# A change to a kernel

A Trainium2 kernel in raw Bass. Each change is traced through the code before it is run; then its result is given, and at the end why.

## The inputs

From the reference program:

~~~python
D_MODEL = 1024
BATCH = 1
SEQ = 1024
DEPTH = 1
DEC_BATCH = 1
DEC_SEQ = 32
PAST_LEN = 1024
CHUNK = 64
Q_BLOCK = 128
HEAD_DIM = 64
FOX_HEADS = 8
DSA_HEADS = 8
DSA_KV_HEADS = 2
IDX_HEADS = 4
IDX_DIM = 64
IDX_TOPK_MAX = 256
ROPE_THETA = 500000.0
ROT_DIM = HEAD_DIM // 4
FOX_WIDTH = FOX_HEADS * HEAD_DIM
DSA_WIDTH = DSA_HEADS * HEAD_DIM
DSA_KV_WIDTH = DSA_KV_HEADS * HEAD_DIM
MIX_WIDTH = FOX_WIDTH + DSA_WIDTH
D_FF = -(-8 * D_MODEL // (3 * 256)) * 256
ALPHA = (2 * DEPTH) ** 0.25
BETA = (8 * DEPTH) ** -0.25
LN_EPS = 1e-5
FORGET_BIAS_INIT = 3.0
IN_SIZES = (FOX_WIDTH, FOX_WIDTH, FOX_WIDTH, FOX_HEADS,
            DSA_WIDTH, DSA_KV_WIDTH, DSA_KV_WIDTH, IDX_HEADS * IDX_DIM, IDX_DIM, IDX_HEADS)
IN_WIDTH = sum(IN_SIZES)
IN_VALUE_PARTS = (2, 6)
kernel_name = "fox_dsa_hybrid_stream_step"
_drawn_inputs = setup_inputs
def setup_inputs(seed: int = 0) -> dict:
    key = jax.random.key(seed)
    ks = jax.random.split(key, 20)
    f32 = jnp.float32
    n = lambda k, s: jax.random.normal(k, s, f32)
    x_prompt = n(ks[0], (BATCH, SEQ, D_MODEL))
    x_sample = n(ks[1], (DEC_BATCH, DEC_SEQ, D_MODEL))
    cache_fox_k = n(ks[2], (DEPTH, DEC_BATCH, PAST_LEN, FOX_HEADS, HEAD_DIM))
    cache_fox_v = n(ks[3], (DEPTH, DEC_BATCH, PAST_LEN, FOX_HEADS, HEAD_DIM)) * BETA
    cache_fox_logf = jax.nn.log_sigmoid(FORGET_BIAS_INIT + n(ks[4], (DEPTH, DEC_BATCH, PAST_LEN, FOX_HEADS)))
    cache_dsa_k = n(ks[5], (DEPTH, DEC_BATCH, PAST_LEN, DSA_KV_HEADS, HEAD_DIM))
    cache_dsa_v = n(ks[6], (DEPTH, DEC_BATCH, PAST_LEN, DSA_KV_HEADS, HEAD_DIM)) * BETA
    cache_idx_k = n(ks[7], (DEPTH, DEC_BATCH, PAST_LEN, IDX_DIM))
    col_scale = jnp.concatenate([jnp.full((sz,), BETA if i in IN_VALUE_PARTS else 1.0, f32)
                                 for i, sz in enumerate(IN_SIZES)])
    w_in = n(ks[8], (DEPTH, D_MODEL, IN_WIDTH)) * D_MODEL ** -0.5 * col_scale
    b_forget = FORGET_BIAS_INIT + 0.5 * n(ks[9], (DEPTH, FOX_HEADS))
    w_out = n(ks[10], (DEPTH, MIX_WIDTH, D_MODEL)) * MIX_WIDTH ** -0.5 * BETA
    ln1_g = 1.0 + 0.05 * n(ks[11], (DEPTH, D_MODEL))
    ln1_b = 0.02 * n(ks[12], (DEPTH, D_MODEL))
    w_gate = n(ks[13], (DEPTH, D_MODEL, D_FF)) * D_MODEL ** -0.5
    w_up = n(ks[14], (DEPTH, D_MODEL, D_FF)) * D_MODEL ** -0.5 * BETA
    w_down = n(ks[15], (DEPTH, D_FF, D_MODEL)) * D_FF ** -0.5 * BETA
    ln2_g = 1.0 + 0.05 * n(ks[16], (DEPTH, D_MODEL))
    ln2_b = 0.02 * n(ks[17], (DEPTH, D_MODEL))
    return {"x_prompt": x_prompt, "x_sample": x_sample,
            "cache_fox_k": cache_fox_k, "cache_fox_v": cache_fox_v, "cache_fox_logf": cache_fox_logf,
            "cache_dsa_k": cache_dsa_k, "cache_dsa_v": cache_dsa_v, "cache_idx_k": cache_idx_k,
            "w_in": w_in, "b_forget": b_forget, "w_out": w_out, "ln1_g": ln1_g, "ln1_b": ln1_b,
            "w_gate": w_gate, "w_up": w_up, "w_down": w_down, "ln2_g": ln2_g, "ln2_b": ln2_b}
def setup_inputs(seed=0):
    import zlib
    import numpy as np
    out = dict(_drawn_inputs(seed))
    spreads = {}
    factors = {'cache_fox_k': 2.694,
     'cache_fox_logf': 8.0,
     'cache_dsa_k': 3.407,
     'cache_idx_k': 3.069,
     'ln1_b': 2.841,
     'ln2_b': 2.88}
    for name, (base, spread) in spreads.items():
        noise = np.random.default_rng([zlib.crc32(name.encode()), seed]).standard_normal(out[name].shape)
        drawn = base * np.exp(spread * noise) if base else spread * noise
        out[name] = __import__('jax').numpy.asarray(drawn.astype(out[name].dtype))
    for name, factor in factors.items():
        out[name] = (out[name] * factor).astype(out[name].dtype)
    return out
~~~

## The kernel

This version passes the check below. Parts that the changes do not touch are left out, as marked.

~~~python
import concourse.bass as bass
from concourse import mybir
F32 = mybir.dt.float32
F32R = mybir.dt.float32r
BF16 = mybir.dt.bfloat16
FP16 = mybir.dt.float16
I32 = mybir.dt.int32
I8 = mybir.dt.int8
I16 = mybir.dt.int16
U16 = mybir.dt.uint16
ALU = mybir.AluOpType
ACT = mybir.ActivationFunctionType
P = 128
D = 1024
KD = D // P
SEQ, NEW, PAST = 1024, 32, 1024
ROWS = SEQ + NEW
# ... lines 18 to 26 left out
D_FF = -(-8 * D // (3 * 256)) * 256
# ... lines 28 to 50 left out
NSEG = len(SEG)
# ... lines 52 to 58 left out
def f32(ap):
    return ap.bitcast(F32)
class Places:
    def __init__(self, nc, start, end):
        self.nc, self.at, self.end = nc, start, end
# ... lines 64 to 71 left out
def build(nc, d):
# ... lines 73 to 101 left out
    c["loaded"] = [nc.alloc_semaphore(f"loaded{i}") for i in range(NT + 1)]
    c["loaded_at"] = [0] * (NT + 1)
    d["down_a"] = nc.dram_tensor("down_a", (7, NB, P, 4 * P), F32, kind="Internal").ap()
    d["down_w"] = nc.dram_tensor("down_w", (4, NB, P, 4 * P), F32, kind="Internal").ap()
    d["kept"] = nc.dram_tensor("kept_rows", (4, P, D), F32, kind="Internal").ap()
# ... lines 107 to 113 stand in the diff
    dsa(nc, d, c)
    c["loaded_at"] = [x + (48, 48, 48, 32, 32, 16, 16, 16, 16)[i] for i, x in enumerate(c["loaded_at"])]
    mix_and_ffn(nc, d, c)
IX = (IDX_H + 1) * HD
# ... lines 118 to 121 left out
          ("fk", [(C_FK, 256)], True), ("fk", [(C_FK + 256, 256)], True),
          ("fq", [(C_FQ, 256)], True), ("fq", [(C_FQ + 256, 256)], True)]
NG = len(GROUPS)
FK = [g[0] for g in GROUPS].index("fk")
# ... lines 126 to 131 stand in the diff
for _g, (_name, _, _tr) in enumerate(GROUPS):
    if _tr:
        UNITS += [(_g, _m, _c) for _m in range(2) for _c in range(NCH)]
    else:
# ... lines 136 to 141 left out
def stack_even(sp, c, c_, to):
    lower, upper, cols = slice(0, HD), slice(HD, P), slice(0, SEQ)
# ... lines 144 to 146 left out
    for part in (lower, upper):
        sp.dma_start(f32(k_hi[part, cols]), f32(c["kT_hi"][lower, c_, cols])).then_inc(c["stacked_even"], 16)
        sp.dma_start(f32(k_lo[part, cols]), f32(c["kT_lo"][lower, c_, cols])).then_inc(c["stacked_even"], 16)
def stack_odd(sp, c, c_):
    lower, upper, cols = slice(0, HD), slice(HD, P), slice(0, SEQ)
    for to, of in (("qT_hi", "qT_lo"), ("kT_hi", "kT_hi"), ("kT_lo", "kT_lo")):
        sp.dma_start(f32(c[to][lower, c_, cols]), f32(c[of][upper, c_, cols])).then_inc(c["stacked_odd"], 16)
def project(nc, d, c):
    from contextlib import ExitStack
    with ExitStack() as ctx:
        def sem(name):
            return ctx.enter_context(nc.semaphore(name))
        tr, rest, end = c["t_region"], c["rest"], c["end"]
        pl = Places(nc, rest, end)
        x_hi = pl("x_hi", [P, KD, ROWS], F32R)
        x_lo = pl("x_lo", [P, KD, ROWS], F32R)
        first = Places(nc, pl.at, pl.at + 4 * KD * 256)
# ... lines 164 to 176 left out
        x_raw = a("x_raw", [P, KD, ROWS], F32)
# ... lines 178 to 187 left out
        w0_raw = b("w0_raw", [P, KD, width(0)], F32)
        w0_hi = b("w0_hi", [P, KD, width(0)], F32R)
        w0_lo = b("w0_lo", [P, KD, width(0)], F32R)
# ... lines 191 to 204 left out
        want = pl("want", [P, NSEG], F32)
# ... lines 206 to 209 left out
        most = pl("most", [P, NSEG], F32)
# ... lines 211 to 215 left out
        pj = ctx.enter_context(nc.psum_tensor("pj", [P, 2, 512], F32))
        pi = ctx.enter_context(nc.psum_tensor("pi", [P, 6 * 512], F32))
        allowed, lowered, offset = (pi[:, c0:c0 + NSEG] for c0 in (1024, 1032, 1040))
        x_loaded, loaded_at = c["loaded"], c["loaded_at"]
        x_hi_done, x_lo_done = sem("x_hi_done"), sem("x_lo_done")
        w0_loaded, w_loaded, w_hi_done, w_lo_done = sem("w0_loaded"), sem("w_loaded"), sem("w_hi_done"), sem("w_lo_done")
# ... lines 222 to 230 left out
        step = sem("step")
# ... lines 232 to 239 left out
        x_rows = d["xT"].rearrange("(k p) n -> k p n", p=P)
# ... lines 241 to 261 left out
        def ranks(j):
# ... lines 263 to 265 left out
            return pi[0:SEG[j][2], at:at + SEG[j][3]]
        def junk(j):
            rows, L = SEG[j][2:]
            if j == NSEG - 1:
                return key_buf[0:rows, :].bitcast(I8)[:, 3072:3072 + L]
            return pi[0:rows, 0:L]
        def marks(i, j):
            at = i * 896
# ... lines 274 to 284 stand in the diff
            return 16 * sum(len(GROUPS[i][1]) for i in range(1, g + 1))
        def stage_value(i):
            return sum({"dkv": 32, "fq": 0}.get(GROUPS[UNITS[STAGED[j]][0]][0], 16)
                       for j in range(i % NSTAGE, i + 1, NSTAGE))
# ... lines 289 to 293 left out
        def ready_in_slot(u):
            k = u - AFTER[0]
            rows = sum(not GROUPS[UNITS[v][0]][2] for v in AFTER)
            return (4 * min(k, rows) + 5 * max(0, k - rows) + 4) // 3
        IDX = [(j, h) for j in range(NSEG) for h in range(IDX_H)]
        last = OF_GROUP[1][IX_GAP]
        BEFORE, BETWEEN = range(last), last
# ... lines 301 to 304 left out
        def _(sp):
            def load_w(g):
                if g >= 2:
                    sp.wait_ge(w_hi_done, g)
                    sp.wait_ge(w_lo_done, g)
                at = 0
                for c0, n in GROUPS[g][1]:
                    sp.dma_start(weights(g)[0][:, :, at:at + n], w_cols[:, :, c0:c0 + n])\
                        .then_inc(w_loaded, 16)
                    at += n
            (c0, n0), (c1, n1) = GROUPS[0][1]
# ... lines 316 to 327 stand in the diff
            for g in range(NG):
                name = GROUPS[g][0]
                if g + 2 < NG:
                    load_w(g + 2)
# ... lines 332 to 384 left out
        def _(act):
            def split_w(g):
# ... lines 387 to 391 left out
                nc.scalar.copy(hi[:, :, 0:n], raw[:, :, 0:n]).then_inc(w_hi_done, 1)
            def copy_out(u):
# ... lines 394 to 420 left out
                nc.scalar.copy(dst, bank(u, rows, n)).then_inc(unit_out, 1)
            def index_hi():
                for t, r0, rows in TILES:
                    act.wait_ge(i_tr, t + 1)
                    src = pi[:, (t % 6) * 512:(t % 6) * 512 + 3 * P].rearrange("p (a r) -> p a r", a=3)
                    nc.scalar.copy(iT_hi[:, :, r0:r0 + rows], src[:, :, 0:rows]).then_inc(i_hi, 1)
            def planes(j):
# ... lines 428 to 430 left out
                nc.scalar.copy(hi_plane(j), halves.bitcast(I16)[:, 1:2 * L:2])
                nc.scalar.copy(lo_plane(j), halves.bitcast(U16)[:, 0:2 * L:2]).then_inc(planes_done, 1)
            def index_relu():
# ... lines 434 to 437 left out
                for n, (j, h) in enumerate(IDX):
# ... lines 439 to 443 left out
                    nc.scalar.activation(relu[n % 2][0:rows, 0:L], pi[0:rows, o:o + L], ACT.Relu)\
                        .then_inc(i_relu, 1)
                    if n in PIECES[PARTS - 1::PARTS]:
                        take(FILLERS[n // PARTS])
# ... lines 448 to 462 stand in the diff
                    split_w(g + 1)
                copy_out(u)
            for u in BEFORE:
# ... lines 466 to 473 left out
            def count(plane, j, bias, into):
# ... lines 475 to 477 left out
                rows, col = SEG[j][2], slice(COL[j], COL[j] + 1)
# ... lines 479 to 511 left out
        def _(pool):
# ... lines 513 to 527 left out
            def split_w(g):
# ... lines 529 to 531 left out
                nc.gpsimd.tensor_tensor(lo[:, :, 0:n], raw[:, :, 0:n], f32(hi[:, :, 0:n]), ALU.subtract)\
                    .then_inc(w_lo_done, 1)
# ... lines 534 to 585 left out
        def _(pe):
            def unit(u, ks=range(KD)):
                g, t, ch = UNITS[u]
                n = width(g)
                _, hi, lo = weights(g)
                if ks[0] == 0:
                    if u and u == OF_GROUP[g][0]:
                        pe.wait_ge(w_lo_done, g + 1)
                    if before_in_bank(u) is not None:
                        pe.wait_ge(unit_out, before_in_bank(u) + 1)
# ... lines 596 to 603 stand in the diff
                        pairs = [(hi[:, k, cols], x_hi[:, k, rows]), (hi[:, k, cols], x_lo[:, k, rows]),
                                 (lo[:, k, cols], x_hi[:, k, rows])]
                    else:
                        _, r0, nr = TILES[t]
                        out = bank(u, nr, n)
                        xh, xl = x_hi[:, k, r0:r0 + nr], x_lo[:, k, r0:r0 + nr]
                        pairs = [(xh, hi[:, k, 0:n]), (xh, lo[:, k, 0:n]), (xl, hi[:, k, 0:n])]
                    for i, (l, r) in enumerate(pairs):
                        mm = nc.tensor.matmul(out, l, r, start=(k == 0 and i == 0), stop=(k == KD - 1 and i == 2))
                if ks[-1] == KD - 1:
                    mm.then_inc(unit_done, 1)
            def index_transposes():
                pe.wait_ge(consts, 5)
                for t, r0, rows in TILES:
# ... lines 618 to 621 left out
                    for a_ in range(3):
                        mm = nc.tensor.transpose(pi[:, o + a_ * P:o + a_ * P + rows],
                                                 ix_row[0:rows, t, a_ * P:(a_ + 1) * P], ident[0:rows, 0:rows])
                    mm.then_inc(i_tr, 1)
            def index_scores():
# ... lines 627 to 629 left out
                for n, (j, h) in enumerate(IDX):
# ... lines 631 to 634 left out
                    part, q = slice(HD * (h % 2), HD * (h % 2) + HD), h // 2
                    if t < NT:
                        qs = slice(t * P, t * P + P)
                        for k0 in range(0, L, 512):
                            ks = slice(k0, min(L, k0 + 512))
                            out = pi[:, o + ks.start:o + ks.stop]
# ... lines 641 to 643 left out
                    else:
                        for k0 in range(0, PAST, 512):
                            nc.tensor.matmul(pi[0:NEW, o + k0:o + k0 + 512], iT_new[part, q, :],
                                             past_ik[part, k0:k0 + 512], start=True, stop=True)
                        mm = nc.tensor.matmul(pi[0:NEW, o + PAST:o + KEYS_S], iT_new[part, q, :],
                                              iT_new[part, 2, :], start=True, stop=True)
# ... lines 650 to 659 stand in the diff
            index_scores()
            for u in AFTER[:-1]:
                unit(u)
            pe.wait_ge(ranked, 1)
            pe.wait_ge(logf_done, 1)
            for t, r0, rows in TILES:
                mm = nc.tensor.transpose(pi[0:FOX_H, r0:r0 + rows], c["logf"][0:rows, t, :], ident[0:rows, 0:rows])
            mm.then_inc(lfT_done, 1)
            unit(AFTER[-1])
            pe.wait_ge(unit_out, AFTER[-2] + 1)
            idle_products(nc, 16, bank(AFTER[-2], P, TC), x_hi[:, 0, 0:P], x_hi[:, 0, 0:TC])
        @block.vector
        def _(dve):
            def key_of(j):
# ... lines 674 to 677 left out
                did(nc.vector.tensor_scalar(k, bits, 31, 2 ** 31 - 1, ALU.arith_shift_right, ALU.bitwise_and))
                settled()
                nc.vector.tensor_tensor(k, k, bits, ALU.bitwise_xor).then_inc(key_done, 1)
            n = [0]
            def did(ins):
                n[0] += 1
# ... lines 684 to 696 stand in the diff
            dve.wait_ge(small_loaded, 48)
            dve.wait_ge(unit_out, OF_GROUP[0][-1] + 1)
            did(nc.vector.tensor_tensor(zf[:, :, :], iwff[:, :, IDX_H:IDX_H + FOX_H],
# ... lines 700 to 703 left out
            for t, r0, rows in TILES:
                dve.wait_ge(i_hi, t + 1)
                src = pi[:, (t % 6) * 512:(t % 6) * 512 + 3 * P].rearrange("p (a r) -> p a r", a=3)
                nc.vector.tensor_tensor(iT_lo[:, :, r0:r0 + rows], src[:, :, 0:rows],
                                        f32(iT_hi[:, :, r0:r0 + rows]), ALU.subtract).then_inc(i_lo, 1)
# ... lines 709 to 712 left out
            nc.vector.scalar_tensor_tensor(c["logf"][:, :, :], zf[:, :, :], 0.0, lz[:, :, :], ALU.min,
                                           ALU.subtract).then_inc(logf_done, 1)
# ... lines 715 to 733 left out
            def count(op, plane, j, against, into=cnt):
                if len(counted) >= 2:
                    dve.wait_ge(step, counted[-2])
                nc.vector.tensor_scalar(marks(len(counted) % 2, j), plane(j), one(j, against), 0.0, op, ALU.add,
                                        accum_out=one(j, into)).then_inc(step, 1)
                n[0] += 1
                counted.append(n[0])
            def reach(p, r, part, last):
                cols = SETS[part]
                dve.wait_ge(act_counted, counts_by(p, r, part))
                dve.wait_ge(step, last)
# ... lines 745 to 750 left out
            def move(p, r, part):
                cols, b = SETS[part], 2.0 ** (BITS - 1 - r)
                dve.wait_ge(step, n[0])
# ... lines 754 to 814 left out
            for j0 in range(0, NSEG, 2):
# ... lines 816 to 820 left out
                for s in range(5):
                    for i, j in enumerate(pair):
                        rows, L = SEG[j][2:]
                        e, r, w = flags(j % 2, j), ranks(j), want[0:rows, j:j + 1]
                        if s == 0:
                            if j >= 2:
                                dve.wait_ge(step, n[0] - 1 - i)
                            did(nc.vector.tensor_scalar(e, side(j), 0.0, None, ALU.is_equal))
                            continue
                        dve.wait_ge(step, n[0] - (len(pair) - 1))
                        if s == 1:
                            if j == 3:
                                dve.wait_ge(w_lo_done, NG)
# ... lines 834 to 849 left out
            nc.vector.tensor_tensor_scan(bias_new[:, :], ones[:, 0:NEW], pi[0:FOX_H, SEQ:ROWS], 0.0, ALU.mult,
                                         ALU.subtract).then_inc(c_done, 1)
# ... lines 852 to 863 left out
        for i, it in enumerate(items):
# ... lines 865 to 870 left out
        return min(it.i for it in self.items if self.parts[part][0][0] < it.keys)
class Piece:
    def __init__(self, batch, part, at):
        self.batch, self.part, self.at = batch, part, at
        self.items = batch.items[batch.first_item(part):]
        self.cols = slice(at * P, (at + len(self.items)) * P)
# ... lines 877 to 886 left out
        for batch, part in parts:
            self.pieces.append(Piece(batch, part, sum(len(x.items) for x in self.pieces)))
        self.cols = slice(0, sum(len(x.items) for x in self.pieces) * P)
# ... lines 890 to 893 left out
        self.step, self.weighted, self.logits, self.joined = None, [], [], []
def one_by_one(batches):
    return [[(batch, part)] for batch in batches for part in range(len(batch.parts))]
def plan(batches, parts_of_steps, ahead):
# ... lines 898 to 900 left out
        batch.first, batch.last = own[0], own[-1]
# ... lines 902 to 914 left out
    before = list(reversed(batches[0].items))
    items = before + [it for slot in slots for it in slot.logits]
    for n, it in enumerate(items):
        it.n = n
        it.opens_area = all(o.batch is not it.batch for o in items[:n])
        it.small = it.batch.b % 2 == 1 and not it.sample
        it.after = [o for o in items[:n] if o.sample or it.sample or o.small == it.small][-1:]
        if it.sample:
            it.after = items[max(0, n - 2):n]
    did = 0
    for it in before:
        did += 1
        it.biased = did
# ... lines 928 to 931 left out
        for it in slot.logits:
# ... lines 933 to 952 left out
        after = batches[batch.b + 2]
# ... lines 954 to 970 left out
def attention(nc, ctx, pl, exps, scales, c, tag, batches, parts_of_steps, ahead, source, loads, pe_first, act_first, dve_first, logits, bias,
              sample_values, sample_cols, places, out_sample, sp_beside=None, act_beside=None, pool_beside=None,
              dve_beside=None, pe_between=None, act_between=None, dve_between=None, spread=False, idle=(0, 0, 0)):
    def sem(name):
        return ctx.enter_context(nc.semaphore(f"{tag}_{name}"))
    ident = c["ident"]
    steps, slots, before, items = plan(batches, parts_of_steps, ahead)
    spread = before[1::2] if spread else []
    if spread:
        for n, it in enumerate(before):
# ... lines 981 to 1008 left out
        at = 1024 if it.small else 0
# ... lines 1010 to 1086 left out
        for it in before:
# ... lines 1088 to 1138 left out
        for it in before:
# ... lines 1140 to 1162 left out
    def _(pool):
        scaled = [0]
        def values(g):
            i = groups.index(g)
            if scaled[0]:
                pool.wait_ge(normed, scaled[0])
            if i >= 2:
                pool.wait_ge(pv_done, batches[closes[groups[i - 2]]].last.k + 1)
            v = source(pool, g)
            nc.gpsimd.tensor_copy(v_parts[g % 2][:, :, 0:HD], v).then_inc(v_hi_done, 1)
            pool.wait_ge(v_hi_done, i + 1)
            nc.gpsimd.tensor_tensor(v_parts[g % 2][:, :, HD:2 * HD], v, f32(v_parts[g % 2][:, :, 0:HD]),
                                    ALU.subtract).then_inc(v_lo_done, 1)
# ... lines 1176 to 1195 left out
    def _(dve):
# ... lines 1197 to 1221 left out
        for it in before:
# ... lines 1223 to 1225 left out
        for slot in slots:
            for batch in slot.joined:
                if batch.sample:
                    finish(batch)
                else:
                    dve.wait_ge(tail_done, batch.b + 1)
                    for out, view, _ in places(batch):
                        last = nc.vector.tensor_tensor(out, view(sums(batch)[0:HD, :]), out, ALU.add)
# ... lines 1234 to 1239 left out
            if x and not x.sample:
# ... lines 1241 to 1248 left out
                nc.vector.tensor_tensor(eT_lo[s][:, x.cols], pt[:, x.k % TR_BANKS, x.cols], f32(eT_hi[s][:, x.cols]),
                                        ALU.subtract).then_inc(freed, 1)
            if dve_beside:
                dve_beside(dve, slot, 1)
def fox(nc, d, c):
    from contextlib import ExitStack
    with ExitStack() as ctx:
        def sem(name):
            return ctx.enter_context(nc.semaphore(name))
# ... lines 1258 to 1379 left out
        def dve_first(dve):
# ... lines 1381 to 1385 left out
            for a in range(4):
                for r in range(2):
                    part = slice(r * HD, (r + 1) * HD)
                    col = ((2 * a + r) % 4) * NEW
                    last = nc.vector.tensor_tensor(q_diag[part, a, col:col + NEW], f32(qT_hi[part, a, SEQ:ROWS]),
# ... lines 1391 to 1455 left out
        cols = slice(g * HD, (g + 1) * HD)
# ... lines 1457 to 1461 left out
        _, r0, rows = TILES[t]
        sp.dma_start(c["q_row"][0:rows, t, :], d["dq"][r0:r0 + rows, :]).then_inc(c["loaded"][t], 16)
def dsa(nc, d, c):
    from contextlib import ExitStack
    with ExitStack() as ctx:
        def sem(name):
            return ctx.enter_context(nc.semaphore(name))
# ... lines 1469 to 1494 left out
        q_loaded, loaded_at = c["loaded"], c["loaded_at"]
# ... lines 1496 to 1526 left out
        def transpose_q(pe, n):
            t = Q_ORDER[n]
            rows, q = TILES[t][2], q_bank(n)
            pe.wait_ge(q_loaded[t], loaded_at[t] + 16)
# ... lines 1531 to 1574 left out
        def round_k(act, i):
            x, cols = k_views(i)
            act.wait_ge(k_tr, i + 1)
            nc.scalar.copy(kT_hi[:, 0:2, cols], x).then_inc(k_hi, 1)
# ... lines 1579 to 1599 left out
        def lower_k(dve, i):
            x, cols = k_views(i)
            dve.wait_ge(k_hi, i + 1)
            nc.vector.tensor_tensor(kT_lo[:, 0:2, cols], x, f32(kT_hi[:, 0:2, cols]), ALU.subtract).then_inc(k_lo, 1)
        def lower_q(dve, n):
# ... lines 1605 to 1610 left out
            for r in range(2):
                part, other = slice(r * HD, (r + 1) * HD), slice((1 - r) * HD, (2 - r) * HD)
                if t < NT:
                    last = nc.vector.scalar_tensor_tensor(qT[other, r::2, cols], q[part, :, :], SCALE,
# ... lines 1615 to 1688 left out
        last = batches[2 * NT - 1]
# ... lines 1690 to 1699 left out
        def act_beside(act, slot):
# ... lines 1701 to 1704 left out
            for k in W_ACT.get(n, ()):
                act.wait_ge(w_loaded[k % W_RAW], w_at[k % W_RAW] + 16 * (k // W_RAW + 1))
                nc.scalar.copy(w_hi[:, k, :], w_raw[k % W_RAW][:, :]).then_inc(wo_hi_done, 1)
            if n == M_FIRST:
                act.wait_ge(S["sems"]["pv_done"], batches[NT - 1].last.k + 1)
                act.wait_ge(S["sems"]["normed"], 2 * (both + 1))
                nc.scalar.copy(mT_hi[:, :, :], mT[:, :, first_cols]).then_inc(m_hi, 1)
# ... lines 1712 to 1727 left out
class Norm:
# ... lines 1729 to 1735 left out
        self.step, self.var_done, self.rstd_done = self.signals = signals
# ... lines 1737 to 1740 left out
    def settled(self, dve, ins):
        self.n += 1
        ins.then_inc(self.step, 1)
        dve.wait_ge(self.step, self.step_at())
# ... lines 1745 to 1751 left out
    def half(self, t, h):
        ins = self.nc.vector.bn_stats(self.stats[:, t, 6 * h:6 * h + 6], self.y[:, t, 512 * h:512 * h + 512])
        self.n += 1
        ins.then_inc(self.step, 1)
    def gather(self, dve, t):
        dve.wait_ge(self.step, self.step_at())
# ... lines 1758 to 1783 left out
def mix_out(nc, d, c, sem, pp, t_rows):
# ... lines 1785 to 1805 left out
    py = pp[:, 4:8, :].rearrange("p b n -> p (b n)")
    x_loaded, x_at = c["loaded"][5:7], c["loaded_at"][5:7]
    w_lo_done, m_hi, m_lo = c["wo_lo_done"], c["mT_hi_done"], c["mT_lo_done"]
# ... lines 1809 to 1813 left out
    def sync(sp):
        def load_x(p):
# ... lines 1816 to 1818 left out
            if p == 2:
                sp.wait_ge(x_loaded[0], x_at[0] + 32)
            sp.dma_start(x_row[p % 2][:, :], d["x"][r0:r0 + rows, :]).then_inc(x_loaded[p % 2], 16)
# ... lines 1822 to 1825 left out
        sp.wait_ge(x_loaded[0], x_at[0] + 16)
        sp.dma_start(rows_out[0:NEW, NT, :], d["x"][SEQ:ROWS, :]).then_inc(x_loaded[0], 16)
        for p in range(2, NT):
            load_x(p)
    def tensor(pe, before_last, within_last):
        for p in range(NT):
# ... lines 1832 to 1838 left out
            for half in range(2):
                cols = slice(512 * half, 512 * half + 512)
                out = py[:, 1024 * (p % 2) + 512 * half:1024 * (p % 2) + 512 * half + 512]
                for k in range(KD):
                    if p == 0 and half == 0:
                        pe.wait_ge(w_lo_done, k + 1)
# ... lines 1845 to 1865 left out
    def scalar(act):
        def mix_hi(p):
# ... lines 1868 to 1873 left out
            nc.scalar.copy(high[:, :, 0:rows], mT[:, :, r0:r0 + rows]).then_inc(m_hi, 1)
        mix_hi(1)
        act.wait_ge(tr_done, 1)
        nc.scalar.copy(mT[:, :, SEQ:ROWS], pt).then_inc(s_copied, 1)
        for p in range(2, NT):
# ... lines 1879 to 1881 left out
            if p == SAMPLE_AT + 1:
                act.wait_ge(product, SAMPLE_AT + 1)
                nc.scalar.copy(s_lower[:, :], ys[NEW:2 * NEW, :]).then_inc(s_copied, 1)
# ... lines 1885 to 1905 left out
    def vector(dve, beside):
        for n, p in enumerate(order_of_places):
            rows, t = TILES[MIX_ORDER[p]][2], MIX_ORDER[p]
            if p == NT:
                y = rows_out[0:NEW, NT, :]
                dve.wait_ge(x_loaded[0], x_at[0] + 32)
# ... lines 1912 to 1916 left out
            else:
# ... lines 1918 to 1922 left out
                dve.wait_ge(x_loaded[p % 2], x_at[p % 2] + 16 * (p // 2 + 1 + (p % 2 == 0 and p > 0)))
# ... lines 1924 to 1930 left out
NB = D_FF // (2 * P)
# ... lines 1932 to 1939 left out
S_OUT = 2 * NB + 3
# ... lines 1941 to 1946 left out
DOWN = [("A11", "B11", 0), ("A12", "B21", 0), ("S2", "T2", 4), ("S1", "T1", 0), ("S4", "B22", 0), ("S3", "T3", 4), ("A22", "T4", 0)]
A_AT = {"A11": 0, "A12": 1, "A22": 2, "S1": 3, "S2": 4, "S3": 5, "S4": 6}
W_AT = {"T1": 0, "T3": 1, "T4": 2, "T2": 3}
OPENS = [True, False, True, True, False, False, True]
# ... lines 1951 to 1961 stand in the diff
    return s + 1 - sum(1 for p in range(2, 7) if p * NB + NB - 1 < s)
def added_at(p, i, k):
    return sum(4 * len(ADDED[x]) for x in range(p)) + i * len(ADDED[p]) + k + 1
# ... lines 1965 to 1970 left out
S_HIGHS = {"first": ["B12", "B22 kept", "B11", "B21"], "T1": ["T1"], "T2": ["T2"], "rest": ["T3", "T4", "B22"]}
EARLY = [("S", "first"), ("B11", 0), ("B11", 1), ("B11", 2), ("B21", 0)]
# ... lines 1973 to 1986 left out
def copied(name, j, part=None):
# ... lines 1988 to 2000 left out
def mix_and_ffn(nc, d, c):
    from contextlib import ExitStack
    with ExitStack() as ctx:
        def sem(name):
            return ctx.enter_context(nc.semaphore(name))
# ... lines 2006 to 2012 left out
        first = -(-nc.sbuf_base // 64) * 64
# ... lines 2014 to 2037 left out
        for name, at in (("T1", [gated_at + j * 2 * D for j in range(4)]),
                         ("T2", [c["x_row0_at"], c["x_row0_at"] + 2 * D, c["ln1_gain_at"], c["ln1_gain_at"] + 2 * D])):
# ... lines 2040 to 2056 left out
        at = Places(nc, gated_at, spare_at)
# ... lines 2058 to 2068 left out
        w_mixed, w_hi_done, w_lo_done, product_done = sem("w_mixed"), sem("w_hi_done"), sem("w_lo_done"), sem("product_done")
# ... lines 2070 to 2073 left out
        (t_loaded, t_stored, s_stored), (t_loaded_at, t_stored_at, s_stored_at) = c["loaded"][6:9], c["loaded_at"][6:9]
# ... lines 2075 to 2084 left out
        NM = 2 * NB
# ... lines 2086 to 2114 left out
        def _(sp):
            def load(m):
                if m >= 2:
                    sp.wait_ge(w_lo_done, NQ * (m - 1))
# ... lines 2119 to 2131 left out
            def load_t(n):
# ... lines 2133 to 2137 left out
                for f in range(2):
                    rows = d["w_down"][(2 * b + f) * P:(2 * b + f + 1) * P, :].rearrange("p (h n) -> p h n", h=2)
                    sp.dma_start(t_parts[n % 2][:, 2 * f:2 * f + 2, :], rows[:, :, at:at + 2 * P]).then_inc(t_loaded, 16)
# ... lines 2141 to 2147 left out
            def load_step(s):
                p, b = s // NB, s % NB
                left, right, _ = DOWN[p]
                if s >= RAWS:
                    sp.wait_ge(lo_done, s - RAWS + 1)
                else:
                    sp.wait_ge(*[(w_lo_done, NP - NQ), (product_done, NP - NQ + 3), (w_lo_done, NP), (product_done, NP - NQ + 6)][s])
                if left[0] == "S":
                    sp.wait_ge(s_stored, s_stored_at + 16 * (b + 1))
                else:
                    sp.wait_ge(a_stored, 48 * (b + 1))
                raw, loaded = raws[s % RAWS], raw_loaded[s % RAWS]
                sp.dma_start(raw[:, 0:4 * P], d["down_a"][A_AT[left], b]).then_inc(loaded, 16)
                if wide(s):
                    f = 2 * b + p
                    sp.dma_start(raw[:, 4 * P:12 * P], d["w_down"][f * P:(f + 1) * P, :]).then_inc(loaded, 16)
                elif right == "B22":
                    f = 2 * b + 1
                    sp.dma_start(raw[:, 4 * P:8 * P], d["w_down"][f * P:(f + 1) * P, 512:D]).then_inc(loaded, 16)
                else:
                    sp.wait_ge(t_stored, t_stored_at + 32 * (b + 1))
                    sp.dma_start(raw[:, 4 * P:8 * P], d["down_w"][W_AT[right], b]).then_inc(loaded, 16)
# ... lines 2170 to 2175 left out
            sp.wait_ge(h_tr, transposed("T4", 3))
            load(1)
            sp.dma_start(d["kept"].rearrange("t p n -> p t n"), y[:, 4:NT, :]).then_inc(rows_moved, 16)
            for m in range(NM):
                if m % 2 == 0 and m:
                    store_a(m // 2 - 1)
                    store_s(m // 2 - 1)
                for n in T_OF.get(m, ()):
                    store_t(n)
                for n in T_OF.get(m + 1, ()):
                    load_t(n)
                if m + 2 < NM:
# ... lines 2188 to 2195 stand in the diff
            store_a(NB - 1)
            load_step(6)
            store_s(NB - 1)
            load_step(7)
            for s in range(8, STEPS):
                load_step(s)
# ... lines 2202 to 2211 left out
            for i, t in enumerate(LN_ROUND[1][2:]):
                for half in range(2):
                    sp.wait_ge(shifted_done, 2 * i + half + 1)
                    cols = slice(512 * half, 512 * half + 512)
# ... lines 2216 to 2218 left out
        def _(pe):
# ... lines 2220 to 2261 left out
            pe.wait_ge(w_lo_done, 1)
# ... lines 2263 to 2272 left out
            pe.wait_ge(w_lo_done, 2)
# ... lines 2274 to 2280 left out
            pe.wait_ge(w_lo_done, 3)
# ... lines 2282 to 2285 left out
            pe.wait_ge(w_lo_done, 4)
# ... lines 2287 to 2293 left out
            pe.wait_ge(w_lo_done, 5)
# ... lines 2295 to 2302 left out
            pe.wait_ge(w_lo_done, 6)
            pe.wait_ge(h_lo, lowered_at("T4", 3))
            products(5, 5).then_inc(product_done, 1)
            pe.wait_ge(w_lo_done, 7)
            pe.wait_ge(c22_done, 1)
            products(6, 6).then_inc(product_done, 1)
            for m in range(1, NM):
                for q in range(NQ):
                    n = m * NQ + q
                    pe.wait_ge(w_lo_done, n + 1)
# ... lines 2313 to 2333 left out
            def before_tile(p, i):
                if p == 0:
                    pe.wait_ge(*((c11_done, NB) if i < 2 else (u3_done, NM)))
                elif p == 1:
                    pe.wait_ge(added, added_at(0, i, 2))
                elif p == 2:
                    pe.wait_ge(*((c12_done, NM) if i < 2 else (sample_out, 3)))
# ... lines 2341 to 2357 left out
            def sample_product(s):
# ... lines 2359 to 2361 left out
                if s == 0:
                    pe.wait_ge(c21_done, NM)
# ... lines 2364 to 2372 left out
            for p in range(7):
                first, late = p * NB, (p + 1) * NB - TILE_BY_TILE[p]
# ... lines 2375 to 2389 left out
        def _(act):
            def split(n):
# ... lines 2392 to 2403 left out
                nc.scalar.copy(w_hi[n % 2][:, :, :], weight(m, name)).then_inc(w_hi_done, 1)
# ... lines 2405 to 2416 left out
            def highs(name, j):
# ... lines 2418 to 2420 left out
                nc.scalar.copy(cols_of(j)(hi[name]), bank_area(name, j)).then_inc(h_hi, 1)
            def sample_highs(part):
                if part == "first":
                    act.wait_ge(h_tr, transposed("S", "first"))
                    nc.scalar.copy(s_sum("T4"), s_block("B12")).then_inc(h_hi, 1)
                    nc.scalar.copy(s_sum("B22"), s_block("B22")).then_inc(h_hi, 1)
                    for of in ("B11", "B21"):
                        nc.scalar.copy(s_cols(hi[of]), s_block(of)).then_inc(h_hi, 1)
# ... lines 2429 to 2431 left out
                for name in S_HIGHS[part]:
                    nc.scalar.copy(s_cols(hi[name]), s_sum(name)).then_inc(h_hi, 1)
            def keep_p1(m):
# ... lines 2435 to 2437 left out
                nc.scalar.copy(two(p1[:, :]), area("X")).then_inc(p1_copied, 1)
# ... lines 2439 to 2485 left out
            def split_step(s):
# ... lines 2487 to 2492 left out
                elif before % NB == NB - 1 and not wide(before):
                    act.wait_ge(tile_done, 4 * (before // NB + 1))
                else:
                    act.wait_ge(use_done, uses_up_to(before))
                nc.scalar.copy(hs[:, 0:n], raws[s % RAWS][:, 0:n]).then_inc(hi_done, 1)
            for s in range(STEPS):
# ... lines 2499 to 2501 left out
                elif s == 3:
                    act.wait_ge(s_kept, NB)
                    act.wait_ge(c12_done, NM)
                    nc.scalar.copy(a_pair[:, :, 0:NEW], a_s[:, :, :]).then_inc(pair_hi, 1)
                elif s == S_OUT:
                    act.wait_ge(use_done, 2 * NB)
                    act.wait_ge(c12_done, NM)
# ... lines 2509 to 2515 left out
        def _(pool):
            mix_gpsimd(pool)
            def split(n):
# ... lines 2519 to 2522 left out
                nc.gpsimd.tensor_tensor(w_lo[n % 2][:, :, :], weight(m, SCHEME[q][0]), f32(w_hi[n % 2][:, :, :]),
                                        ALU.subtract).then_inc(w_lo_done, 1)
# ... lines 2525 to 2530 left out
            def differences(name, j):
# ... lines 2532 to 2543 left out
                nc.gpsimd.tensor_tensor(t_rows[name][j][:, :], left[:, :], right[:, :], ALU.subtract).then_inc(rows_made, 1)
# ... lines 2545 to 2587 left out
        def _(dve):
            def mix_weights(m, names):
                dve.wait_ge(w_loaded[m % 2], w_at[m % 2] + 16 * (m // 2 + 1))
                for name in names:
                    if m >= 1:
                        dve.wait_ge(w_lo_done, NQ * (m - 1) + at_of(m - 1, Q_OF[name]) + 1)
# ... lines 2594 to 2598 left out
            def lower_step(s):
                n = 12 * P if wide(s) else 8 * P
                _, hs, ls = slots[s % SLOTS]
                dve.wait_ge(hi_done, s + 1)
                nc.vector.tensor_tensor(ls[:, 0:n], raws[s % RAWS][:, 0:n], f32(hs[:, 0:n]), ALU.subtract).then_inc(lo_done, 1)
            def sum_activations(b):
                dve.wait_ge(times_up, 3 * (b + 1))
                dve.wait_ge(c11_done, b + 1)
                if b == NB - 1:
                    dve.wait_ge(w_lo_done, NP)
# ... lines 2609 to 2612 left out
                def part(i):
                    return s_parts[b == NB - 1][:, i - 1, :].rearrange("p (c n) -> p c n", c=2)
                a11, a12, a21, a22 = (prompt(of_gated(x)) for x in ("C11", "C21", "C12", "C22"))
                for i, (out, left, right, op) in enumerate(((part(1), a21, a22, ALU.add), (part(3), a11, a21, ALU.subtract),
                                                            (part(2), part(1), a11, ALU.subtract),
                                                            (part(4), a12, part(2), ALU.subtract))):
                    if i >= 2:
                        dve.wait_ge(s_summed, 4 * b + 2 * i - 3)
                    nc.vector.tensor_tensor(out, left, right, op).then_inc(s_summed, 1)
            def sum_weights(n):
                dve.wait_ge(t_loaded, t_loaded_at + 32 * (n + 1))
                b11, b12, b21, b22 = (t_parts[n % 2][:, i, :] for i in range(4))
                for i, (out, left, right) in enumerate(((b11, b12, b11), (b12, b22, b12), (b22, b22, b11), (b21, b22, b21))):
                    if i >= 2:
                        dve.wait_ge(t_summed, 4 * n + i)
                    nc.vector.tensor_tensor(out, left, right, ALU.subtract).then_inc(t_summed, 1)
            def lows(name, j):
                if name == "S":
                    return sample_lows(j)
                dve.wait_ge(h_hi, copied(name, j))
                nc.vector.tensor_tensor(cols_of(j)(lo[name]), bank_area(name, j), f32(cols_of(j)(hi[name])), ALU.subtract)\
                    .then_inc(h_lo, 1)
            def sample_lows(part):
                dve.wait_ge(h_hi, copied("S", part))
                if part == "first":
                    for name, left, right in (("T1", s_sum("T4"), s_block("B11")), ("T2", s_sum("B22"), s_sum("T1")),
# ... lines 2639 to 2643 left out
                        nc.vector.tensor_tensor(s_sum(name), left, right, ALU.subtract).then_inc(t_made, 1)
                    for of in ("B11", "B21"):
                        last = nc.vector.tensor_tensor(s_cols(lo[of]), s_block(of), f32(s_cols(hi[of])), ALU.subtract)
                else:
                    for name in S_HIGHS[part]:
                        last = nc.vector.tensor_tensor(s_cols(lo[name]), s_sum(name), f32(s_cols(hi[name])), ALU.subtract)
# ... lines 2650 to 2670 left out
            for m in range(NM):
# ... lines 2672 to 2679 left out
                if m and m + 1 < NM:
# ... lines 2681 to 2692 left out
                for x in T_OF.get(m, ())[:1]:
                    sum_weights(x)
                if m == NM - 1:
                    lower_step(0)
                dve.wait_ge(product_done, n + 6)
                if up:
                    dve.wait_ge(times_up, 3 * b + 1)
                nc.vector.tensor_tensor(two(other[:, :] if up else of_gated("C21")), two(u3[:, :]), area("V"), ALU.subtract)\
                    .then_inc(c21_done, 1)
                if m == NM - 1:
                    lower_step(1)
                if m + 1 < NM:
                    mix_weights(m + 1, ("S4",) if m else ("S1", "S2", "S3", "S4"))
                for x in T_OF.get(m, ())[1:]:
                    sum_weights(x)
                dve.wait_ge(product_done, n + 7)
                if up:
                    dve.wait_ge(times_up, 3 * b + 2)
                nc.vector.tensor_tensor(two(other[:, :] if up else of_gated("C12")), area("Z"), two(u2[:, :]), ALU.add)\
                    .then_inc(c12_done, 1)
            def add(p, i):
                dve.wait_ge(tile_done, 4 * p + i + 1)
                if p == 0:
                    dve.wait_ge(rows_moved, 48)
                for k, (t0, half) in enumerate(ADDED[p]):
                    o, new = y[:, t0 + i, 512 * half:512 * half + 512], pp[:, DOWN[p][2] + i, :]
                    before = added_before(p, (t0, half))
                    if before is None:
                        ins = nc.vector.scalar_tensor_tensor(o, o, ALPHA, new, ALU.mult, ALU.add)
                    else:
                        dve.wait_ge(added, added_at(before, i, ADDED[before].index((t0, half))))
                        ins = nc.vector.tensor_tensor(o, o, new, ALU.subtract if p == 6 else ALU.add)
# ... lines 2725 to 2728 left out
            def add_samples():
                o = y[0:NEW, NT, :].rearrange("p (h n) -> p h n", h=2)
                dve.wait_ge(use_done, 2 * NB)
# ... lines 2732 to 2830 left out
~~~

## The check

Each version is built for the chip and then run in the instruction-level simulator with its race detector on. The run must end, and the outputs must be finite and agree with the reference within bounds. A version can fail by a data race, a semaphore race, a deadlock, NaN or inf, wrong values, a read of memory that it has not written, or a refusal by the build. The simulator fills memory that was never written with NaN and refuses most reads of bytes that still belong to an earlier tile.

## Change 1, to the kernel above

~~~diff
--- before.py
+++ after.py
@@ -107,7 +107,7 @@
     for name in ("stacked_even", "stacked_odd", "kb_loaded0", "c_done", "bias_stored", "lf_loaded"):
         c[name] = nc.alloc_semaphore("fox_" + name)
     project(nc, d, c)
-    c["loaded_at"] = [x + 32 * (k < KD) for k, x in enumerate(c["loaded_at"])]
+    c["loaded_at"] = [x + 48 * (k < KD) for k, x in enumerate(c["loaded_at"])]
     for name in ("dsa_k_loaded", "wo_hi_done", "wo_lo_done", "mT_hi_done", "mT_lo_done"):
         c[name] = nc.alloc_semaphore(name)
     fox(nc, d, c)
@@ -126,6 +126,7 @@
 PARTS = 8
 IX_GAP = 3
 TOGETHER = 4
+X_PARTS = [slice(0, TOGETHER * P), slice(TOGETHER * P, ROWS)]
 def width(g):
     return sum(n for _, n in GROUPS[g][1])
 UNITS = []
@@ -274,11 +275,12 @@
             return key_buf[0:SEG[j][2], :].bitcast(BF16)[:, at:at + SEG[j][3]]
         def bank_number(u):
             if u < AFTER[0]:
-                return u if u < TOGETHER else u % 2
+                return u if u < 2 * TOGETHER else u % 2
             return (0, 2, 3, 4, 1)[(u - AFTER[0]) % 5]
         def bank(u, rows, n):
             b = bank_number(u)
-            return pj[0:rows, b, 0:n] if b < 2 else pi[0:rows, 512 * (b + 1):512 * (b + 1) + n]
+            at = 512 * ((b + 1) % 6)
+            return pj[0:rows, b, 0:n] if b < 2 else pi[0:rows, at:at + n]
         def before_in_bank(u):
             return max((v for v in range(u) if bank_number(v) == bank_number(u)), default=None)
         def loads_of(g):
@@ -316,12 +318,15 @@
             sp.dma_start(w0_raw[:, :, n0:n0 + n1], w_cols[:, :, c1:c1 + n1]).then_inc(w0_loaded, 16)
             for k in range(KD):
                 sp.dma_start(w0_raw[:, k, 0:n0], w_cols[:, k, c0:c0 + n0]).then_inc(x_loaded[k], 16)
-                sp.dma_start(x_raw[:, k, :], x_rows[k]).then_inc(x_loaded[k], 16)
+                sp.dma_start(x_raw[:, k, X_PARTS[0]], x_rows[k][:, X_PARTS[0]]).then_inc(x_loaded[k], 16)
+            for k in range(KD):
+                sp.wait_ge(x_hi_done, k + 1)
+                sp.dma_start(x_raw[:, k, X_PARTS[1]], x_rows[k][:, X_PARTS[1]]).then_inc(x_loaded[k], 16)
             sp.dma_start(cos[:, :, :], d["cos"]).then_inc(small_loaded, 16)
             sp.dma_start(sin[:, :, :], d["sin"]).then_inc(small_loaded, 16)
             sp.dma_start(bf[:, :], d["b_forget"].partition_broadcast(P)).then_inc(small_loaded, 16)
             load_w(1)
-            sp.wait_ge(x_lo_done, KD)
+            sp.wait_ge(x_lo_done, 2 * KD)
             for r in range(2):
                 sp.dma_start(past_ik[r * HD:(r + 1) * HD, :], d["past_ikT"]).then_inc(past_loaded, 16)
             n_out = 0
@@ -448,15 +453,20 @@
                     if h == 1 and j >= 1:
                         planes(j - 1)
                 planes(NSEG - 1)
+            act.wait_ge(step, 1)
+            nc.scalar.copy(most[:, 0:1], want[:, 0:1])
             act.wait_ge(w0_loaded, 16)
             for k in range(KD):
                 act.wait_ge(x_loaded[k], loaded_at[k] + 32)
                 last = nc.scalar.copy(w0_hi[:, k, :], w0_raw[:, k, :])
                 if k == KD - 1:
                     last.then_inc(w_hi_done, 1)
-                nc.scalar.copy(x_hi[:, k, :], x_raw[:, k, :]).then_inc(x_hi_done, 1)
+                nc.scalar.copy(x_hi[:, k, X_PARTS[0]], x_raw[:, k, X_PARTS[0]]).then_inc(x_hi_done, 1)
+            for k in range(KD):
+                act.wait_ge(x_loaded[k], loaded_at[k] + 48)
+                nc.scalar.copy(x_hi[:, k, X_PARTS[1]], x_raw[:, k, X_PARTS[1]]).then_inc(x_hi_done, 1)
             split_w(1)
-            act.wait_ge(x_lo_done, KD)
+            act.wait_ge(x_lo_done, 2 * KD)
             def take(u):
                 g = UNITS[u][0]
                 if u == OF_GROUP[g][0] and 1 <= g < NG - 1:
@@ -596,8 +606,8 @@
                     if bank_number(u) >= 2 and u >= AFTER[0]:
                         pe.wait_ge(i_relu, len(IDX))
                 for k in ks:
-                    if u == 0:
-                        pe.wait_ge(x_lo_done, k + 1)
+                    if u in (0, TOGETHER):
+                        pe.wait_ge(x_lo_done, u // TOGETHER * KD + k + 1)
                     if GROUPS[g][2]:
                         out = bank(u, P, TC)
                         cols, rows = slice(t * P, (t + 1) * P), slice(ch * TC, (ch + 1) * TC)
@@ -650,10 +660,11 @@
                     mm.then_inc(i_qk, 1)
                     if n in PIECES:
                         unit(FILLERS[n // PARTS], range(KD)[n % PARTS * KD // PARTS:(n % PARTS + 1) * KD // PARTS])
-            for k in range(KD):
-                for u in range(TOGETHER):
-                    unit(u, (k,))
-            for u in BEFORE[TOGETHER:]:
+            for first in (0, TOGETHER):
+                for k in range(KD):
+                    for u in range(first, first + TOGETHER):
+                        unit(u, (k,))
+            for u in BEFORE[2 * TOGETHER:]:
                 unit(u)
             index_transposes()
             unit(BETWEEN)
@@ -684,13 +695,17 @@
                 ins.then_inc(step, 1)
             def settled():
                 dve.wait_ge(step, n[0])
-            for k in range(KD):
-                dve.wait_ge(x_hi_done, k + 1)
-                last = nc.vector.tensor_tensor(w0_lo[:, k, :], w0_raw[:, k, :], f32(w0_hi[:, k, :]), ALU.subtract)
-                if k == KD - 1:
-                    last.then_inc(w_lo_done, 1)
-                nc.vector.tensor_tensor(x_lo[:, k, :], x_raw[:, k, :], f32(x_hi[:, k, :]), ALU.subtract)\
-                    .then_inc(x_lo_done, 1)
+            did(nc.vector.memset(want[:, 0:1], 0.0))
+            for part in range(2):
+                for k in range(KD):
+                    dve.wait_ge(x_hi_done, part * KD + k + 1)
+                    if part == 0:
+                        last = nc.vector.tensor_tensor(w0_lo[:, k, :], w0_raw[:, k, :], f32(w0_hi[:, k, :]), ALU.subtract)
+                        if k == KD - 1:
+                            last.then_inc(w_lo_done, 1)
+                    cols = X_PARTS[part]
+                    nc.vector.tensor_tensor(x_lo[:, k, cols], x_raw[:, k, cols], f32(x_hi[:, k, cols]), ALU.subtract)\
+                        .then_inc(x_lo_done, 1)
             dve.wait_ge(consts, 2)
             for j in range(4):
                 did(nc.vector.tensor_copy(c["causal_s16"][j * NEW:(j + 1) * NEW, :], c["causal16"][0:NEW, 0:NEW]))
@@ -1951,11 +1966,8 @@
 TILE_BY_TILE = [4, 0, 0, 3, 0, 0, LATE]
 ADDED = [[(0, 1), (4, 0), (4, 1)], [(0, 0)], [(0, 1)], [(4, 1)], [(0, 1)], [(4, 0), (4, 1)], [(4, 0)]]
 STEPS = 7 * NB
-T_TWICE = (5, 9, 13, 17)
-T_OF = {}
-for _m in range(3, 2 * NB - 1):
-    _n = sum(len(x) for x in T_OF.values())
-    T_OF[_m] = range(_n, _n + 1 + (_m in T_TWICE))
+T_OF = {m: (m - 2,) for m in range(2, 2 * NB - 2)}
+T_OF[2 * NB - 2], T_OF[2 * NB - 1] = (2 * NB - 4, 2 * NB - 3), (2 * NB - 2, 2 * NB - 1)
 def wide(s):
     return s < 2 * NB
 def uses_up_to(s):
@@ -2188,8 +2200,8 @@
                     load(m + 2)
             sp.wait_ge(s_stored, s_stored_at + 16 * (NB - 1))
             sp.dma_start(y[:, 6:NT, :], d["kept"][2:4].rearrange("t p n -> p t n")).then_inc(rows_moved, 16)
+            load_step(0)
             sp.wait_ge(t_stored, t_stored_at + 16 * NM)
-            load_step(0)
             sp.dma_start(y[:, 4:6, :], d["kept"][0:2].rearrange("t p n -> p t n")).then_inc(rows_moved, 16)
             for s in range(1, 6):
                 load_step(s)
~~~

### Trace

1. The diff, in order.
 - `loaded_at` grows by 48 instead of 32 for the first KD entries.
 - `X_PARTS` cuts x into columns 0:512 and 512:1056.
 - `bank_number` gives units 0 to 7 their own banks, and `bank` wraps modulo 6 into `pi`.
 - SP loads x in two parts, and the wait on `x_lo_done` becomes 2*KD.
 - ACT gains a wait on `step` and a copy of `want` into `most`, and rounds x in two parts.
 - PE waits in units 0 and 4, and runs units 0 to 3 and then 4 to 7 interleaved over k.
 - DVE gains a counted memset of `want` and lowers x in two parts.
 - `T_OF` is redrawn.
 - SP's `load_step(0)` moves above the wait on `t_stored`.

2. Semaphores of the x load. For each k, `x_loaded[k]` gets 16 from w0 and 16 from part 0. The third DMA follows `sp.wait_ge(x_hi_done, k + 1)`, and ACT raises that only after `loaded_at[k] + 32`. Can the third increment stand in for one of the first two? It cannot, because it is issued after both have landed. That meets the Trainium skill's warning in "DMA: Bandwidth & Descriptors" about in-flight DMAs that share one semaphore. The total per k is 48, which matches the new `loaded_at`.

3. Ordering of x. DVE at part 1, k=0 waits `x_hi_done >= 9`; ACT's ninth increment is part 1, k=0. At k=7 the value is 16. PE unit 4 at k=0 waits `x_lo_done >= 9`, and at k=7 waits 16. Tiles 0 to 3 read columns 0:512 and tiles 4 to 7 read 512:1024, so each group waits for its own part. SP waits `x_hi_done` only for part 0, which ACT produces without part 1. No cycle arises here.

4. Banks. Units 0 and 1 use `pj`. Units 2 to 7 give (b+1)%6 = 3, 4, 5, 0, 1, 2, six distinct banks of `pi`. The AFTER numbers 2, 3, 4 still map to 3, 4, 5. Interleaved groups therefore never share a zero region. Can an index transpose overwrite an uncopied unit? `IX_GAP` = 3 makes BEFORE run past group 0's nine tiles, through units 8 to 11. Unit 10 waits for `unit_out >= 9`, as unit 8 last held bank 0. PE has thus seen units 0 to 7 copied out before `index_transposes()`. That closes it.

5. The added memset and copy. DVE's first counted instruction makes `step` 1, and ACT waits for 1 before reading `want[:, 0:1]`, so the read has a writer. All partitions of column 0 are written. Later DVE writes to `want` or `most` follow `x_hi_done`, raised by a later ACT copy on the strictly FIFO queue. DVE's own `step` targets use `n[0]`, which counts the new instruction. The placement of `want` and any other writer of it are in left-out lines, so nothing can be concluded against it.

6. `T_OF` by hand. D_FF = 11*256 = 2816, NB = 11, NM = 22. Formerly m ran from 3 to 20, with doubles at 5, 9, 13, 17: 18 + 4 = 22 entries, and none at m = 21. Now m = 2 has (0,), m = 10 has (8,), m = 19 has (17,), m = 20 has (18, 19) and m = 21 has (20, 21). Each of 0 to 21 occurs once, and the tuples slice properly. The last iteration now holds two sums.

7. DVE at m = 21. The printed order is:
 - `for x in T_OF.get(m, ())[:1]: sum_weights(x)`, which is sum_weights(20);
 - `if m == NM - 1: lower_step(0)`;
 - the c21 subtraction, then `if m == NM - 1: lower_step(1)`;
 - `for x in T_OF.get(m, ())[1:]: sum_weights(x)`, which is sum_weights(21).

 `lower_step(s)` begins with `dve.wait_ge(hi_done, s + 1)`. Hence sum_weights(21) stands behind `hi_done >= 2` on DVE's queue.

8. What raises `hi_done`? ACT's `split_step(s)` copies `raws[s % RAWS]` and increments it. That data comes from SP's `load_step(s)`, which signals `raw_loaded`. The question is whether SP can reach `load_step(0)` and `load_step(1)` before sum_weights(21). In the SP loop at m = 21, `for n in T_OF.get(m, ()): store_t(n)` issues store_t(20) and store_t(21). The body of `store_t` is left out; a store of summed weights must follow the `t_summed` increments, or it would read unsummed bytes. If it waits there, SP already stops before `load_step(0)`.

9. The cycle can also be tested without relying on that spot. After the loop the new SP order is `load_step(0)`, then `sp.wait_ge(t_stored, t_stored_at + 16 * NM)`, then the `kept` rows, then `for s in range(1, 6): load_step(s)`. Is 16*NM = 352 every store? `load_step` treats `32 * (b + 1)` as the two column halves of block b, so 16 belongs to each n, and 352 needs n = 21. That store needs sum_weights(21); sum_weights(21) needs lower_step(1); lower_step(1) needs `hi_done >= 2`; this needs the raw buffer of step 1, from `load_step(1)`; and that call lies behind the wait for 352. The moved `load_step(0)` frees only the first link.

10. Could another line break the loop? `load_step(0)` itself is wide and waits only on `w_lo_done`, `s_stored` or `a_stored`, so it does not need `t_stored`. Step 1 likewise does not need it, but SP's program order holds it back. The old table finished all sums at m = 20, before either lower_step, so the old order had no cycle.

11. Weighing. The x and bank hunks close by the printed waits; their riskiest access, the transposes into `pi`, closes on `unit_out`. The redrawn `T_OF` leaves sum 21 behind `lower_step(1)`, while SP needs that sum before it loads step 1. This holds on every schedule, since both queues follow program order. The forecast is that SP, ACT and DVE wait for each other for ever near the end of the gate and up phase.

Verdict before the run: it deadlocks (chance of passing: 4 in 100).

### Result

The version failed with a semaphore race.

~~~text
SemaphoreRace: DVE (I-18257) waits for semaphore $106 loaded6 >= 800, which can be met by SP (I-9492) (incremented it to 784), SP (I-9493) (incremented it to 800) and also by SP (I-9495) (incremented it to 816), SP (I-9496) (incremented it to 832): on hardware the wait may pass after either.
~~~

## Trying a fix

DVE's wait is the one in `sum_weights(n)`. For `loaded6` the base is 48 for x, 16 from `build` and likely 64 from `mix_out`'s odd tiles, so 128. Then 800 is n = 20: SP's 784 and 800 are the two DMAs of `load_t(20)`, 816 and 832 those of `load_t(21)`. The new `T_OF[2 * NB - 1]` pairs 20 and 21, so SP issues both loads at m = 20, while DVE waits for 20 at m = 21. Parts of both can make up 800. Load 21 must come after load 20's counted increments; a wait in `load_t` supplies that for every pair. The same pair puts sum 21 behind `lower_step(1)`, the cycle of step 9, so here the pairs are made to end at m = 20.

~~~diff
--- before.py
+++ after.py
@@ -1967,6 +1967,6 @@
 ADDED = [[(0, 1), (4, 0), (4, 1)], [(0, 0)], [(0, 1)], [(4, 1)], [(0, 1)], [(4, 0), (4, 1)], [(4, 0)]]
 STEPS = 7 * NB
-T_OF = {m: (m - 2,) for m in range(2, 2 * NB - 2)}
-T_OF[2 * NB - 2], T_OF[2 * NB - 1] = (2 * NB - 4, 2 * NB - 3), (2 * NB - 2, 2 * NB - 1)
+T_OF = {m: (m - 2,) for m in range(2, 2 * NB - 4)}
+T_OF.update((m, (2 * m + 2 - 2 * NB, 2 * m + 3 - 2 * NB)) for m in range(2 * NB - 4, 2 * NB - 1))
 def wide(s):
     return s < 2 * NB
@@ -2148,4 +2148,6 @@
                     sp.wait_ge(t_stored, t_stored_at + 16 * t_issued[0])
                 b, at = n // 2, n % 2 * 2 * P
+                if n:
+                    sp.wait_ge(t_loaded, t_loaded_at + 32 * n)
                 for f in range(2):
                     rows = d["w_down"][(2 * b + f) * P:(2 * b + f + 1) * P, :].rearrange("p (h n) -> p h n", h=2)
~~~

Each `load_t` now follows the full count of the loads before it, so no later increment can stand in. The table gives 0 to 15 at m = 2 to 17, then (16, 17), (18, 19) and (20, 21) at 18 to 20: 22 entries, all summed before `lower_step(0)`. The new wait needs only DMAs already issued. Remaining risks are left-out waits that may depend on the table, and the early `load_step(0)`, whose raw buffer may overlap bytes still in use. Chance of passing: 77 in 100.

The patched version passed the check.

The run confirms that the patched version passes, with no chip run. The wait in `load_t` cures the race but adds more order than needed: both loads of a pair no longer overlap. The redrawn table gives up the two sums at m = 21. No run tested either hunk alone, or the cycle. "Load 21 must come after load 20's counted increments" is too strict: coming after DVE's wait for load 20 would do as well. The base 128 rests partly on left-out lines.

## Why change 1 failed

For a wait for at least a count, an uncounted increment is safe when it is ordered after that wait or after the increments that the wait counted. A second load issued directly behind the first has neither order from the printed lines.

The old table also had pairs, with the same wait on DVE. There each pair followed single entries, and a single load follows the previous iteration's store in SP's order. In the change, the reported pair directly follows another pair. Whether that is the difference is not shown: of `load_t`'s waits only `sp.wait_ge(t_stored, t_stored_at + 16 * t_issued[0])` is printed, in the patch's context, and the condition over it is not.

By the Trainium skill's "DMA: Bandwidth & Descriptors", a chip could go wrong too: two DMAs in flight on one semaphore can let a wait pass over stale bytes.

The trace in hindsight. Step 6 missed the fault, though its counts hold. It recounted `T_OF`, noted (18, 19) and (20, 21), and closed because "the tuples slice properly". No step took up `dve.wait_ge(t_loaded, t_loaded_at + 32 * (n + 1))` with two loads in flight. Step 2 had applied that very warning to `x_loaded`, where a wait separates the DMAs, but it was never applied to `t_loaded`. The `load_t(n)` loop issuing both, beside a wait counting only the first, was the place to look. The old table's pairs passed with that wait, but that did not show that the redrawn pairs were safe.

The cycle of steps 7 to 9 does follow from the printed order. It was not run to that point, because the race was reported instead; the error was to end the search at the cycle. The patched version does not have it: its table finishes the sums at m = 20, ahead of both `lower_step` calls.

To carry over. When a schedule table is redrawn so that two loads counted on one DMA semaphore can be in flight together, check each wait on it: it is enough that the wait asks for the total of all loads that may be in flight, or that the later load is issued only after the earlier one's full count or after the wait for it. Do this even where a cycle elsewhere has already been found.
